# A change to a kernel

A Trainium2 kernel in raw Bass. Each change is traced through the code before it is run; then its result is given, and at the end why.

## The inputs

From the reference program:

~~~python
D_MODEL = 1024
BATCH = 1
SEQ = 1024
DEPTH = 1
HEAD_DIM = 64
SWA_HEADS = 8
SWA_KV_HEADS = 2
SWA_WINDOW = 128
DSA_HEADS = 8
DSA_KV_RANK = 128
IDX_HEADS = 8
IDX_DIM = 64
IDX_TOPK_MAX = 256
DSA_QBLOCK = 128
REL_BUCKETS = 32
REL_MAX_DIST = 128
N_SELF_HEADS = SWA_HEADS + DSA_HEADS
MEM_LEN = 256
MEM_HEADS = 4
MEM_HEAD_DIM = D_MODEL // MEM_HEADS
D_FF = 4 * D_MODEL
DN_ALPHA = (2.0 * DEPTH) ** 0.25
DN_BETA = (8.0 * DEPTH) ** -0.25
LN_EPS = 1e-5
NEG_INF = -1e30
IN_SPLITS = (SWA_HEADS * HEAD_DIM,
             SWA_KV_HEADS * HEAD_DIM,
             SWA_KV_HEADS * HEAD_DIM,
             DSA_HEADS * HEAD_DIM,
             DSA_KV_RANK,
             IDX_HEADS * IDX_DIM,
             IDX_DIM,
             IDX_HEADS)
D_IN = sum(IN_SPLITS)
MIX_WIDTH = (SWA_HEADS + DSA_HEADS) * HEAD_DIM
GRID_W = 64
CTX_LEN = 256
N_MIXERS = 2
M_HEADS = 4
M_DV = D_MODEL // M_HEADS
M_DK = M_DV // 2
M_CHUNK = 128
F_GROUPS = 8
F_GROUP_DIM = D_MODEL // F_GROUPS
def setup_inputs(seed=0):
    out = dict(first_inputs(seed))
    for name, value in second_inputs(seed + 1).items():
        if name != "x":
            out[name + "_2"] = value
    return out
def setup_inputs(seed=0):
    import zlib
    import numpy as np
    out = dict(_drawn_inputs(seed))
    spreads = {}
    factors = {'b_in': 4.199,
     'swa_sinks': 22.079,
     'dsa_kv_norm_g': 6.282,
     'idx_k_ln_g': 5.163,
     'idx_k_ln_b': 8.0,
     'b_o': 2.748,
     'xa_bq': 52.223,
     'xa_bkv': 4.273,
     'xa_bo': 2.711,
     'b_up': 3.939,
     'b_down': 2.961,
     'ffn_conv_b_2': 7.803}
    for name, (base, spread) in spreads.items():
        noise = np.random.default_rng([zlib.crc32(name.encode()), seed]).standard_normal(out[name].shape)
        drawn = base * np.exp(spread * noise) if base else spread * noise
        out[name] = __import__('jax').numpy.asarray(drawn.astype(out[name].dtype))
    for name, factor in factors.items():
        out[name] = (out[name] * factor).astype(out[name].dtype)
    return out
~~~

## The kernel

This version passes the check below. Parts that the changes do not touch are left out, as marked.

~~~python
from contextlib import ExitStack
import numpy as np
import concourse.bass as bass
from concourse import mybir
F32 = mybir.dt.float32
F32R = mybir.dt.float32r
BF16 = mybir.dt.bfloat16
I32 = mybir.dt.int32
ALU = mybir.AluOpType
ACT = mybir.ActivationFunctionType
AX = mybir.AxisListType
P = 128
D = 1024
T = 1024
NT = T // P
# ... lines 16 to 18 left out
NH = 8
# ... lines 20 to 66 left out
PLACES = ("first", "out", "query0", "banded", "ix0", "ix1", "turned", "ada", "query1")
# ... lines 68 to 70 left out
def pick_rounds(n, i):
    g = NH * n + i + NH
    if g < len(FIRST_ROUNDS):
        a = sum(FIRST_ROUNDS[:g])
        return FIRST, a, a + (FIRST_ROUNDS[g] + 1) // 2, a + FIRST_ROUNDS[g]
    m, r = (n + 2, 0) if i == NH - 1 else (n + 1, 4 * i + 4)
    return (m, max(r - 1, 0), r + 1, r + 3 if r + 4 < BITS else BITS) if picking(m) else None
# ... lines 78 to 80 left out
for _slot in A_SLOTS:
    if pick_rounds(*_slot):
        for _job in sign_rounds(*[pick_rounds(*_slot)[j] for j in (0, 1, 3)]):
            UC[_job] = len(UC)
def shared_jobs(n, i):
# ... lines 86 to 98 left out
    if k > FIRST and picking(k):
        jobs["ix0"] = ("ix", k, h, 0)
# ... lines 101 to 127 left out
def build_program(nc, I, out):
    with ExitStack() as ctx:
# ... lines 130 to 213 left out
        den = view(ROWf, 2152, (NH,))
        sd = view(ROWf, 2160, (NH,))
        es = view(ROWf, 2168, (NH,))
# ... lines 217 to 312 left out
        def s(name):
            if name not in S:
                S[name] = sem(name)
            return S[name]
# ... lines 317 to 429 left out
        def _(sp):
# ... lines 431 to 445 left out
            def load_up(g, c, raw, done):
                for half in range(2):
                    sp.dma_start(raw.rearrange("p (k n) -> p k n", k=KC)[:, :, P * half:P * half + P],
                                 w_u[:, bass.ds(g * BW + (P * c + FF2 * half), P)].rearrange("(k p) n -> p k n", p=P)).then_inc(done, 16)
# ... lines 450 to 459 left out
            def mods_out(n):
                job = ("ada", 3 * n + 2)
                sp.wait_ge(u_free[U_BANK[job]], U_AT[job] + 1)
# ... lines 463 to 575 left out
        def _(pe):
# ... lines 577 to 620 left out
            every = slice(None)
# ... lines 622 to 624 left out
            def product_t(n0, b0, x_hi, x_lo, ready=None):
                for j in range(4):
                    w = split_weights(b0 + j)
                    for t in range(NT):
                        if j == 0 and ready:
                            ready(t)
                        product(bank_t(n0 + 8 * j + t)[:, 0:HALF], [(pair(x_hi, x_lo, every, k, slice(t * P, t * P + P)),
# ... lines 632 to 649 left out
            def column_tile(n, b, c, h):
                w = [cut(v[b % 2], b) for v in (WHI, WLO)]
                product(bank(n)[:, 0:BW], [(pair(*w, every, k, slice(c * P, c * P + P)), (XH0[h][:, k, :], XL0[h][:, k, :]))
# ... lines 653 to 677 left out
            for q, (k0, k1) in enumerate(MI_K):
                split_weights(MI0 + q)
                w = [cut(v[(MI0 + q) % 2], MI0 + q) for v in (WHI, WLO)]
                for t in range(NT):
                    n, at = mi_tile(t), slice(t % 4 * P, t % 4 * P + P)
# ... lines 683 to 708 left out
            for h in range(NH):
                hp = slice(DH * (h % 2), DH * (h % 2) + DH)
# ... lines 711 to 719 left out
            def shared(job):
                b, at = U_BANK[job], U_AT[job]
# ... lines 722 to 730 left out
            def freed(job):
                pe.wait_ge(u_free[U_BANK[job]], U_AT[job] + 1)
            def window_logits(m, e):
                o, c0 = shared(("a_log", m, e)), ORDER[m]
                lo, q = max(c0 - 1, 0), slice(c0 * P, c0 * P + P)
                width, r = (c0 + 1 - lo) * P, e % 2
                hp = slice(DH * r, DH * r + DH)
# ... lines 738 to 758 left out
            def index_dots(k, h, c):
                o, hp, b = shared(("ix", k, h, c)), slice(DH * (h % 2), DH * (h % 2) + DH), ORDER[k]
# ... lines 761 to 770 left out
            def latent_query(n, r):
                o, q, hp = shared(("query", n, r)), slice(ORDER[n] * P, ORDER[n] * P + P), slice(DH * r, DH * r + DH)
# ... lines 773 to 822 left out
            for n, i in A_SLOTS:
                g, jobs = NH * n + i, shared_jobs(n, i)
                def job(place):
                    if place in jobs:
                        kinds[jobs[place][0]](*jobs[place][1:])
                if 0 <= g + 1 < NH * NT:
                    sparse_logits(g + 1)
                for place in ("first", "out", "query0", "banded"):
                    job(place)
                if 0 <= g - 1 < NH * NT:
                    sparse_transposes(g - 1)
                job("ix0")
                if 0 <= g - 2 < NH * NT:
                    sparse_values(g - 2)
                for place in ("ix1", "turned", "ada", "query1"):
                    job(place)
# ... lines 839 to 855 left out
            for j in range(2):
                for j2 in (2 * j, 2 * j + 1):
                    w = split_weights(XQ0 + j2)
                    for f in range(2):
                        for h in range(2):
                            o = bank(FT["xq"] + 4 * j2 + 2 * f + h)
                            product(o, [(pair(*w, every, k, slice(f * P, f * P + P)),
# ... lines 863 to 903 left out
            def up1(g):
                for j in range(2):
                    pe.wait_ge(s("w_lo"), g * 4 + (F1 + 1 + j))
                    for f in range(2):
                        for h in range(2):
                            n = FT["up"] + 4 * j + 2 * f + h
                            pe.wait_ge(f_free, g * 8 + (n - 3))
                            product(PS[:, n % 4, :], [(pair(*W_UP[j], every, k, slice(f * P, f * P + P)),
                                                       pair(X_HI, X_LO1, every, k, slice(h * BW, h * BW + BW))) for k in range(KC)]
                                    ).then_inc(f_ready, 1)
            def down1(g, j, t, n):
                pe.wait_ge(t_free, g * 16 + (n - 3))
                product(PS[:, 4 + n % 4, :], [(pair(H_HI, H_LO, every, k, slice(t * P, t * P + P)),
# ... lines 917 to 1040 left out
            for n in range(8):
# ... lines 1042 to 1044 left out
                product(bank(FT["mq"] + n)[:, 0:BW],
                        [(pair(*w, every, k, slice(f * P, f * P + P)), (XM_HI[h][:, k, :], XM_LO[:, k, h * BW:h * BW + BW]))
# ... lines 1047 to 1070 left out
            for h in range(MH):
                for half in range(2):
                    pe.wait_ge(t_free, TT["mk"] + 4)
                    pe.wait_ge(f_free, FT["mkf"] + 4)
                    o = bank(FT["kT"] + 2 * h + half)
                    for j in range(4):
                        m = pe.transpose(o[:, j * P:j * P + P], KK[:, 4 * half + j, h * P:h * P + P], ident[:, :])
# ... lines 1078 to 1096 left out
            def up2_tile(o, part, h, buf):
                return product(o, [(pair(*W_UP[buf], every, k, slice(part * P, part * P + P)),
# ... lines 1099 to 1123 left out
            def terms2(t, ks, c0, buf):
                return [(pair(H_HI, H_LO, every, hidden_slot(c0 + k), slice(t * P, t * P + P)),
# ... lines 1126 to 1161 left out
        def _(act):
            own = [0]
            def mark(ins):
                ins.then_inc(own_act, 1)
                own[0] += 1
            def settled():
                act.wait_ge(own_act, own[0])
# ... lines 1169 to 1224 left out
            def column_out(n, name, dst, f, h):
                empty(n, dst[:, f, BW * h:BW * h + BW], bias=cols[:, COLS[name][0] + f:COLS[name][0] + f + 1])
            for f in range(3):
                column_out(FT["qa1"] + f, "qa", Q[:, 0:4, :], f, 0)
            for i in range(KC, 2 * KC):
                x0_high(i)
            act.activation(cx[:, :, :].rearrange("p k c -> p (k c)"), cols[:, COLS["c"][0]:COLS["c"][1]],
                           ACT.Silu).then_inc(s("cx_ready"), 1)
            act.wait_ge(s("ln_done"), NT)
            attn_in = s("attn_in")
            act.dma_start(mrow[:, 0:P], I["b_in"][0, 640:768].partition_broadcast(P)).then_inc(s("misc_in"), 16)
            act.dma_start(mrow[:, P:2 * P], I["b_in"][0, 1280:1408].partition_broadcast(P)).then_inc(s("misc_in"), 16)
            act.dma_start(mrow[:, 2 * P:MISC], I["b_in"][0, 1920:1992].partition_broadcast(P)).then_inc(s("misc_in"), 16)
            act.dma_start(kvg, I["dsa_kv_norm_g"][0].partition_broadcast(P)).then_inc(s("misc_in"), 16)
            act.dma_start(ikg[:, 0, :], I["idx_k_ln_g"][0].partition_broadcast(P)).then_inc(s("misc_in"), 16)
            act.dma_start(ikg[:, 1, :], I["idx_k_ln_b"][0].partition_broadcast(P)).then_inc(s("misc_in"), 16)
            act.dma_start(wuk, I["dsa_w_uk"][0].rearrange("h c d -> c h d")).then_inc(s("wuk_in"), 16)
            act.dma_start(wuv, I["dsa_w_uv"][0].rearrange("h c d -> c h d")).then_inc(attn_in, 16)
            act.dma_start(sink, I["swa_sinks"][0].partition_broadcast(P)).then_inc(attn_in, 16)
            for i, (f, h) in enumerate(QA_LAST):
                column_out(FT["qa2"] + i, "qa", Q[:, 0:4, :], f, h)
                if i == 3:
                    split_block(2)
            for f in range(4):
                for h in range(2):
                    column_out(FT["iq"] + 2 * f + h, "iq", iqT, f, h)
                    if (f, h) in ((0, 1), (2, 1)):
                        split_block(3 + f // 2)
            for h in range(2):
                a, z = BW * h, BW * h + BW
                empty(FT["ka"] + h, kaS[:, h, :], bias=cols[:, COLS["ka"][0]:COLS["ka"][1]])
                act.wait_ge(f_free, FT["ka"] + h + 1)
                for kv in range(2):
                    for r in range(2):
                        mark(act.activation(kaT[DH * r:DH * r + DH, kv, a:z], kaS[DH * kv:DH * kv + DH, h, :], ACT.Copy))
                if h == 0:
                    split_block(MI0)
            empty(FT["ukT"], wukT.rearrange("p a b -> p (a b)"))
            split_block(MI0 + 1)
            split_block(MI0 + 2)
            act.wait_ge(s("qb_in"), 16)
            act.wait_ge(s("mi_half"), 2)
            act.activation(WHI[QB0 % 2][:, :], QB_RAW, ACT.Copy).then_inc(s("w_hi"), 1)
            split_block(QB0 + 1)
            root(1, 16)
            act.wait_ge(f_ready, FT["qb1"] + 4)
            for f in range(4):
                column_out(FT["qb1"] + f, "qb", Q[:, 4:8, :], f, 1)
            act.wait_ge(s("vb_out"), 32)
            bt = bias_d.tensor
            for g in range(2):
                for h4 in range(2):
                    act.dma_start(bias[:, g * NH + 4 * h4:g * NH + 4 * h4 + 4, :],
                                  bass.AP(bt, (g * NH + 4 * h4) * P * N_BIAS + P - 1,
                                          [[N_BIAS - 1, P], [P * N_BIAS, 4], [1, 2 * P]])).then_inc(attn_in, 16)
            act.dma_start(far, bass.AP(bt, NH * P * N_BIAS, [[0, P], [P * N_BIAS, NH]]), allow_slow_non_contiguous=True).then_inc(attn_in, 16)
            for f in range(2):
                column_out(FT["qb0a"] + f, "qb", Q[:, 4:8, :], f, 0)
            for i, dst in ((0, cT), (2, ikT)):
                for h in range(2):
# ... lines 1285 to 1297 stand in the diff
                o = PS[:, U_BANK[job], :]
                if kind == "a_t":
                    m, b = job[1:]
                    if ORDER[m] == 0:
                        ins = act.activation(PS_T[:, b % 2, 1:4:2, :], o.rearrange("p (a b c) -> p a b c", a=2, b=2)[:, :, 1, :], ACT.Copy)
                    else:
                        ins = act.activation(PS_T[:, b % 2, :, :].rearrange("p a b -> p (a b)"), o, ACT.Copy)
                elif kind == "a_out":
                    m, b = ORDER[job[1]], job[2]
                    ins = act.activation(Q[:, b, m * P:m * P + P], o[:, 0:P], ACT.Copy)
                elif kind == "query":
                    n, r = job[1:]
                    ins = act.activation(QL[:, r:NH:2, :], o.rearrange("p (a b) -> p a b", a=4), ACT.Copy, scale=DH ** -0.5)
                elif kind == "d_out":
                    n = ORDER[job[1]]
                    ins = act.activation(Q[:, 4:8, n * P:n * P + P], o.rearrange("p (a b) -> p a b", a=4), ACT.Copy)
                elif kind == "ix":
                    k, h, c = job[1:]
                    a, z = BW * c, min((ORDER[k] + 1) * P, BW * c + BW)
                    i = NH * (k - FIRST) + h
                    if i >= 2:
                        act.wait_ge(s("ix_s"), i - 1)
                    ins = act.activation(RL[:, h % 2, a:z], o[:, 0:z - a], ACT.Relu, scale=DH ** -0.5)
                else:
                    n, part = job[1] // 3, job[1] % 3
                    if n >= 2 and part == 0:
                        act.wait_ge(s(f"mods_out{n % 2}"), 64 * (n // 2))
                    ins = act.activation(modr[:, n % 2, part, :], o[:, 0:ADA_Q], ACT.Copy)
                ins.then_inc(u_free[U_BANK[job]], 1)
            def count_signs(m, first, last):
                for job in sign_rounds(m, first, last):
                    w = (ORDER[m] + 1) * P
                    act.wait_ge(s("pk_limit"), UC[job] + 1)
                    act.activation(order[:, 0:w], score[:, m % 2, 0:w], ACT.Sign, bias=limit, scale=-1.0,
                                   accum_out=signs).then_inc(s("pk_count"), 1)
            L = (ORDER[FIRST] + 1) * P
            for h in range(NH):
                act.wait_ge(s("ix0_l"), h + 1)
                if h >= 2:
                    act.wait_ge(s("ix_s"), h - 1)
                act.activation(RL[:, h % 2, 0:L], PSf[:, 1024 * (h % 2):1024 * (h % 2) + L], ACT.Relu,
                               scale=DH ** -0.5).then_inc(s("ix0_e"), 1)
            for n, i in A_SLOTS:
                g, jobs = NH * n + i, shared_jobs(n, i)
                def job(place):
                    if place in jobs and jobs[place][0] != "a_log":
                        empty_shared(jobs[place])
                if 0 <= g - 1 < NH * NT:
                    h, L = (g - 1) % NH, (ORDER[(g - 1) // NH] + 1) * P
                    act.wait_ge(s("d_r"), g)
                    act.activation(LG[:, h % 2, 0:L], LG[:, h % 2, 0:L], ACT.Copy, scale=dend[:, h:h + 1]).then_inc(s("d_n"), 1)
                rounds = pick_rounds(n, i)
                for place in ("first", "out", "query0"):
                    job(place)
                if rounds:
                    count_signs(rounds[0], rounds[1], rounds[2])
                if 0 <= g < NH * NT:
                    L = (ORDER[n] + 1) * P
                    act.wait_ge(s("d_m"), g + 1)
                    if g >= 2:
                        act.wait_ge(s("d_t"), g - 1)
                    act.activation(LG[:, g % 2, 0:L], PSf[:, 1024 * (g % 2):1024 * (g % 2) + L], ACT.Exp, bias=nmd[:, i:i + 1],
                                   accum_out=dend[:, i:i + 1]).then_inc(s("d_e"), 1)
                if 0 <= g - 1 < NH * NT:
                    h, L = (g - 1) % NH, (ORDER[(g - 1) // NH] + 1) * P
                    act.wait_ge(s("d_t"), g)
                    if g >= 3:
# ... lines 1365 to 1373 stand in the diff
                    if n2 >= 1:
                        act.wait_ge(u_ready, UJ[("d_out", n2 - 1)] + 1)
# ... lines 1376 to 1383 stand in the diff
                if (n, i) == (NT - 1, 4):
                    split_block(WO0)
            for b in U_COUNT:
                act.wait_ge(u_free[b], U_COUNT[b])
            act.wait_ge(s("resid"), NT)
            for t in range(NT):
                act.activation(Q_HI[:, :, t * P:t * P + P], Q[:, :, t * P:t * P + P], ACT.Copy).then_inc(s("q_hi"), 1)
            split_block(WO0 + 1)
            for j in range(2):
                act.wait_ge(s(f"mods_out{j}"), 64 * 4)
            load_rows((0, I["ln1_g"][0]), (1, I["ln1_b"][0]))
            split_block(WO0 + 2)
            split_block(WO0 + 3)
            def memory_columns(t):
                if t == 5:
                    for k in range(0, KC, 2):
                        empty(FT["memT"] + k // 2, memT[:, k:k + 2, :].rearrange("p a b -> p (a b)"))
            layer_norm(1, memory_columns)
            for f in range(KC):
                empty(FT["xk"] + f, xkT[:, f, :], bias=cols[:, COLS["xk"][0] + f:COLS["xk"][0] + f + 1], width=MEM)
            split_block(XQ0)
            empty_high("xt1", "x1_hi")
            split_block(XQ0 + 1)
            load_rows((0, I["ln2_g"][0]), (1, I["ln2_b"][0]), (2, I["xa_bo"][0]))
            for f in range(KC):
                for h in range(2):
                    empty(FT["xq"] + 2 * f + h, Q[:, f, BW * h:BW * h + BW], bias=cols[:, COLS["xq"][0] + f:COLS["xq"][0] + f + 1])
                    if 2 * f + h in (5, 9, 13):
                        split_block(XQ0 + 2 + (2 * f + h - 5) // 4)
            for i in range(NT + 1):
                if i >= 1:
                    t = i - 1
                    act.wait_ge(s("x_t"), t + 1)
                    act.activation(XPT[:, t % 2, :], PSf[:, 2048 + 1024 * (t % 2):3072 + 1024 * (t % 2)], ACT.Copy).then_inc(s("x_te"), 1)
                if i < NT:
                    act.wait_ge(s("x_m"), i + 1)
                    for h in range(XH):
                        ins = act.activation(XP[:, i % 2, h * MEM:h * MEM + MEM],
                                             PSf[:, 1024 * (i % 2) + h * MEM:1024 * (i % 2) + h * MEM + MEM], ACT.Exp,
                                             bias=xn[:, i % 2, h:h + 1], scale=XD ** -0.5, accum_out=xd[:, i % 2, h:h + 1])
                    ins.then_inc(s("x_p"), 1)
            split_block(XO0 + 1)
            root(2, 2)
            split_block(XO0 + 2)
            split_block(XO0 + 3)
            layer_norm(2)
            empty_high("xt2", "x_hi")
            load_rows((0, I["ln3_g"][0]), (1, I["ln3_b"][0]), (2, I["b_down"][0]))
            with act.Fori(0, N_UP) as g:
                def rectify(m):
                    act.wait_ge(s("hidden1"), g * 8 + (m + 1))
                    act.wait_ge(f_ready, g * 8 + (FT["up"] + m + 1))
                    act.activation(RU[:, m % 4, :], PS[:, (FT["up"] + m) % 4, :], ACT.Relu,
                                   bias=upb[:, m // 4, (m % 4) // 2:(m % 4) // 2 + 1]).then_inc(f_free, 1)
                split(0, g * 48 + loaded(UP0))
                for m in (0, 1):
                    rectify(m)
                split(1, g * 48 + loaded(UP0 + 1))
                for m in (2, 3, 4, 5):
# ... lines 1443 to 1465 left out
            def gate_inputs(name, halves, width):
                act.wait_ge(s("gw_in"), 128)
                for h in range(halves):
                    n, at = FT[name] + h, slice(h * width, h * width + width)
# ... lines 1470 to 1474 left out
            def gates(i, w):
                act.wait_ge(s("g_a"), i + 1)
                mark(act.activation(enm[0:GR, 0:w], bb[0:GR, 0:w], ACT.Exp))
                settled()
                act.activation(enm[0:GR, 0:w], enm[0:GR, 0:w], ACT.Ln, bias=1.0).then_inc(s("g_l"), 1)
            def gates_exp(i, w):
                act.wait_ge(s("g_b"), i + 1)
                mark(act.activation(enm[0:GR, 0:w], tmp[0:GR, 0:w], ACT.Exp, scale=-1.0))
                act.activation(wsr[0:GR, 0:w], lf[0:GR, 0:w], ACT.Exp).then_inc(s("g_e"), 1)
            def weights_ctx(i):
# ... lines 1485 to 1488 left out
                for h in range(MH):
                    ins = act.activation(WIc[:, i % 2, h * P:h * P + P], PS[:, 4, h * P:h * P + P], ACT.Exp,
                                         bias=MPB[:, d * MH + h, c:c + 1], scale=-1.0)
                ins.then_inc(s("m_w"), 1)
            def scan():
                for j, (c, d) in enumerate(X_STEPS):
# ... lines 1495 to 1499 left out
                    for h in range(MH):
                        ins = act.activation(WI[:, i % 2, h * P:h * P + P], PS[:, 0, h * P:h * P + P], ACT.Exp,
# ... lines 1502 to 1504 left out
                    for h in range(MH):
                        ins = act.activation(DD[:, j % 2, h * P:h * P + P], DD[:, j % 2, h * P:h * P + P], ACT.Exp,
# ... lines 1507 to 1512 left out
                    if j >= 2:
                        act.activation(warm, ident[:, 0:1], ACT.Exp)
# ... lines 1515 to 1550 left out
            for h in range(MH):
                for half in range(2):
                    empty(FT["kT"] + 2 * h + half, kT[:, h, BW * half:BW * half + BW])
# ... lines 1554 to 1645 left out
        def _(dve):
            own = [0]
            def mark(ins):
                ins.then_inc(own_dve, 1)
                own[0] += 1
            def settled():
                dve.wait_ge(own_dve, own[0])
# ... lines 1653 to 1661 left out
            def rstd(n, r):
                dve.wait_ge(s("ln_sd"), r)
                mark(dve.reciprocal(rs[:, 0:n], sdv[:, 0:n]))
# ... lines 1665 to 1678 left out
            def tile_rstd(i, t, c=0):
                u = NT * c + t
                dve.wait_ge(s(f"st_s{c}"), NT * i + t + 1)
                mark(dve.reciprocal(rs[:, u:u + 1], sdv[:, u:u + 1]))
# ... lines 1683 to 1764 left out
                settled()
                if b > 0:
                    limit_set(i, dve.scalar_tensor_tensor(limit_i, limit_i, 1 << (b - 1), over_i, ALU.bitwise_xor, ALU.bitwise_xor))
                else:
                    mark(dve.tensor_tensor(limit_i, limit_i, over_i, ALU.bitwise_xor))
            def pick_next(w, v):
                settled()
                mark(dve.scalar_tensor_tensor(over, limit, STEP_UP, limit, ALU.mult, ALU.add))
                settled()
                mark(dve.tensor_scalar(above[:, 0:w], v, over, None, ALU.is_ge, ALU.add, accum_out=cnt))
                settled()
                mark(dve.tensor_scalar(edge, cnt, need, STEP_UP, ALU.is_ge, ALU.mult))
                settled()
                mark(dve.scalar_tensor_tensor(limit, limit, edge, limit, ALU.mult, ALU.add))
            def pick_mask(m, w, v):
                mark(dve.tensor_tensor(edge, limit, side, ALU.mult))
                mark(dve.tensor_scalar(equal[:, 0:w], v, limit, None, ALU.is_equal))
                settled()
                mark(dve.tensor_scalar(above[:, 0:w], v, side, edge, ALU.mult, ALU.is_le))
                settled()
                mark(dve.tensor_scalar(order[:, 0:w], above[:, 0:w], -2.0, float(2 * (w - TOPK)), ALU.mult, ALU.add, accum_out=begun))
                settled()
                mark(dve.tensor_tensor_scan(order[:, 0:w], equal[:, 0:w], equal[:, 0:w], begun, ALU.add, ALU.add))
                settled()
                mark(dve.scalar_tensor_tensor(equal[:, 0:w], order[:, 0:w], 0.0, equal[:, 0:w], ALU.is_le, ALU.mult))
                settled()
                if m >= FIRST + 2:
                    dve.wait_ge(s("d_l"), NH * (m - 1))
                dve.tensor_tensor(MSK[:, m % 2, 0:w], above[:, 0:w], equal[:, 0:w], ALU.subtract).then_inc(s("picked"), 1)
            def pick(m, first, last):
                w = (ORDER[m] + 1) * P
                v = score[:, m % 2, 0:w]
                for i in range(first, last):
                    if i == 0:
                        dve.wait_ge(s("ix_c"), m - FIRST + 1)
                    settled()
                    if i == 0:
                        pick_side(m, w, v)
                    else:
                        pick_bit(m, i, w, v)
                    if i == BITS - 1:
                        pick_next(w, v)
                        settled()
                        pick_mask(m, w, v)
            def window_scores(m, e):
                w0, h0 = P if ORDER[m] == 0 else 0, 4 * (e // 2) + e % 2
                dve.wait_ge(u_ready, UJ[("a_log", m, e)] + 1)
                b = U_BANK[("a_log", m, e)]
                v = PS[:, b, :].rearrange("p (a b) -> p a b", a=2)
                dve.scalar_tensor_tensor(SB[:, h0:h0 + 3:2, w0:], v[:, :, w0:], DH ** -0.5,
                                         bias[:, h0:h0 + 3:2, w0:], ALU.mult, ALU.add).then_inc(u_free[b], 1)
            def window_max(m):
                w0 = P if ORDER[m] == 0 else 0
                for e in range(4):
                    job = ("a_log", m, e)
                    dve.wait_ge(u_free[U_BANK[job]], U_AT[job] + 1)
                mark(dve.tensor_reduce(mx, SB[:, :, w0:], AX.X, ALU.max))
                settled()
                mark(dve.tensor_tensor(mx, mx, sink, ALU.max))
# ... lines 1824 to 1834 stand in the diff
                if k == FIRST:
                    dve.wait_ge(s("ix0_e"), h + 1)
                else:
                    for c in range((L - 1) // BW + 1):
                        job = ("ix", k, h, c)
                        dve.wait_ge(u_free[U_BANK[job]], U_AT[job] + 1)
                if h == 0:
                    dve.tensor_scalar(score[:, k % 2, 0:L], RL[:, 0, 0:L], iwt[:, b, 0:1], None, ALU.mult).then_inc(s("ix_s"), 1)
                else:
                    dve.wait_ge(s("ix_s"), i)
                    dve.scalar_tensor_tensor(score[:, k % 2, 0:L], RL[:, h % 2, 0:L], iwt[:, b, h:h + 1], score[:, k % 2, 0:L],
                                             ALU.mult, ALU.add).then_inc(s("ix_s"), 1)
            for h in range(NH):
                index_sum(FIRST, h)
            dve.wait_ge(s("attn_in"), 16 * 7)
            mark(dve.tensor_tensor(bias[:, NH:2 * NH, :], bias[:, NH:2 * NH, :], over_last(far, 2 * P), ALU.subtract))
            settled()
            for n, i in A_SLOTS:
                g, m = NH * n + i, n + 1
                if 0 <= g < NH * NT:
                    b = ORDER[n]
                    L = (b + 1) * P
                    dve.wait_ge(s("d_l"), g + 1)
                    near = slice(max(b - 1, 0) * P, L)
                    pair = PSf[:, 1024 * (g % 2):1024 * (g % 2) + L]
                    dve.tensor_tensor(pair[:, near], pair[:, near], bias[:, NH + i, (P if b == 0 else 0):], ALU.add).then_inc(s("d_lb"), 1)
# ... lines 1861 to 1882 stand in the diff
                        dve.wait_ge(rows_in, 32 + 16)
                    dve.scalar_tensor_tensor(XR[:, t, :], XR[:, t, :], ALPHA, out_row, ALU.mult, ALU.add).then_inc(s("resid"), 1)
            for t in range(NT):
                v = (slice(None), slice(None), slice(t * P, t * P + P))
                dve.wait_ge(s("q_hi"), t + 1)
                dve.tensor_tensor(Q_LO[v], Q[v], Q_HI[v], ALU.subtract).then_inc(s("q_lo"), 1)
            def x_low(name, sem_, dst, scale=None):
                for h in range(2):
                    v = slice(BW * h, BW * h + BW)
                    for k in range(KC):
                        n = FT[name] + KC * h + k
                        dve.wait_ge(s(sem_), KC * h + k + 1)
                        if scale is None:
                            dve.tensor_tensor(dst[k][:, v], PS[:, n % 4, :], X_HI[:, k, v], ALU.subtract).then_inc(f_free, 1)
                        else:
                            dve.scalar_tensor_tensor(dst[k][:, v], PS[:, n % 4, :], scale(k), X_HI[:, k, v], ALU.mult,
                                                     ALU.subtract).then_inc(f_free, 1)
            def residual(i, name=None):
                dve.wait_ge(rows_in, 32 + 48 * (i + 1))
                for t in range(NT):
                    if name and t % 4 == 0:
                        dve.wait_ge(f_ready, FT[name] + 2 * t + 8)
                    dve.scalar_tensor_tensor(XR[:, t, :], XR[:, t, :], ALPHA, ROW[:, 2, :], ALU.mult,
                                             ALU.add).then_inc(s("resid"), 1)
            def add_tile(name, i, j, t):
                n = TT[name] + 8 * j + t
                dve.wait_ge(s("resid"), NT * i + t + 1)
                dve.wait_ge(t_ready, n + 1)
                v = XR[:, t, HALF * j:HALF * j + HALF]
                ins = dve.tensor_tensor(v, v, PS[:, 4 + n % 4, 0:HALF], ALU.add)
                ins.then_inc(t_free, 1)
                if j == 3:
                    dve.wait_ge(t_free, n + 1)
            dve.wait_ge(rows_in, 32 + 48)
            for j in range(3):
                for t in range(NT):
                    add_tile("wo", 0, j, t)
            layer_norm(1, lambda t: add_tile("wo", 0, 3, t))
            dve.wait_ge(s("mem_in"), 32)
            for j in range(2):
                for t in range(2):
                    n = TT["xv"] + 2 * j + t
                    dve.wait_ge(t_ready, n + 1)
                    dve.tensor_tensor(xv[:, t, BW * j:BW * j + BW], PS[:, 4 + n % 4, :], vrow[:, BW * j:BW * j + BW],
                                      ALU.add).then_inc(t_free, 1)
            x_low("xt1", "x1_hi", X_LO0)
            residual(1, "xt1")
            for i in range(NT + 2):
                if i < NT:
                    dve.wait_ge(s("x_s"), i + 1)
                    mark(dve.tensor_reduce(xm[:, i % 2, :], PSf[:, 1024 * (i % 2):1024 * (i % 2) + 1024]
                                           .rearrange("p (a b) -> p a b", a=XH), AX.X, ALU.max))
                    settled()
                    dve.tensor_scalar(xn[:, i % 2, :], xm[:, i % 2, :], -XD ** -0.5, None, ALU.mult).then_inc(s("x_m"), 1)
                if i >= 2:
                    t = i - 2
                    dve.wait_ge(s("x_o"), t + 1)
                    v = PSf[:, 2048 + 1024 * (t % 2):3072 + 1024 * (t % 2)].rearrange("p (a b) -> p a b", a=8)
                    q = (slice(None), slice(None), slice(t * P, t * P + P))
# ... lines 1942 to 1944 left out
                if i < NT:
                    dve.wait_ge(s("x_p"), i + 1)
                    mark(dve.reciprocal(xd[:, i % 2, :], xd[:, i % 2, :]))
# ... lines 1948 to 1985 left out
            def split_hidden(g):
                for m in range(8):
                    dve.wait_ge(s("squared"), g * 8 + (m + 1))
                    at = (slice(None), m // 2, slice(BW * (m % 2), BW * (m % 2) + BW))
# ... lines 1990 to 2026 left out
            g = slice(0, GR)
# ... lines 2028 to 2049 left out
            def gates_max(steps, MM, first, last):
                for k in range(first, last, 2):
# ... lines 2052 to 2055 left out
                    for e, (c, d) in enumerate(steps[k:k + 2]):
# ... lines 2057 to 2062 left out
                        r = slice(32 * d, 32 * d + 4)
                        mark(dve.tensor_tensor(to, bb[r, last:last + 1], MM[r, last:last + 1], ALU.add))
                    settled()
            def gates_end(w, MM):
                mark(dve.tensor_tensor(tmp[g, 0:w], bb[g, 0:w], MM[g, 0:w], ALU.add))
                for d in range(2):
                    r = slice(32 * d, 32 * d + 4)
# ... lines 2070 to 2089 left out
            def scan():
                for j, (c, d) in enumerate(X_STEPS):
# ... lines 2092 to 2116 left out
                    mark(dve.reciprocal(dn0, dn1))
# ... lines 2118 to 2154 left out
            def head_stats(k):
# ... lines 2156 to 2163 left out
                u = slice(MH * t, MH * t + MH)
# ... lines 2165 to 2167 left out
            def head_rstd(k):
                u = slice(MH * O_TILES[k], MH * O_TILES[k] + MH)
                dve.wait_ge(s("o_sd"), k + 1)
                mark(dve.reciprocal(rs[:, u], sdv[:, u]))
# ... lines 2172 to 2245 left out
            def copy_out(j, t):
                n, at = TT["mout"] + 8 * j + t, slice(HALF * j, HALF * j + HALF)
# ... lines 2248 to 2259 left out
            def new_rstd(t):
                dve.wait_ge(s("x_sd"), t + 1)
                dve.reciprocal(rs[:, NT + t:NT + t + 1], sdv[:, NT + t:NT + t + 1]).then_inc(s("x_rs"), 1)
# ... lines 2263 to 2336 left out
                    if c < 6:
                        split_hidden2(g, c)
                for j in range(2):
                    for t in range(NT):
                        add_down2(g, TT["down2"] + 16 + 8 * j + t, t, j)
                split_hidden2(g, 6)
            for c in range(3, 6):
                convolve2(N_G, c)
                split_hidden2(N_G, c)
            gate_row(128)
            base = TT["down2"] + 16 * (N_G + 1)
            for t in range(NT + 1):
                if t < NT:
                    for i in LAST_ADDS[t]:
                        add_down2(0, base + i, *LAST_TILES[i])
                    dve.wait_ge(t_free, base + LAST_ADDS[t][-1] + 1)
                    tile_stats(t, Q[:, t, :], RMS_EPS, True)
                if t >= 1:
                    branch_scale(5, t - 1)
        @block.gpsimd
        def _(pool):
            pool.memset(relb[0:NB + 1, :], 1.0).then_inc(s("relb_one"), 1)
            pool.memset(ident[:, :], 0.0).then_inc(s("pool_c"), 1)
            pool.wait_ge(s("pool_c"), 1)
            pool.affine_select(out=ident[:, :], in_=ident[:, :], compare_op=ALU.not_equal, fill=1.0, base=0,
                               pattern=[[-1, P]], channel_multiplier=1).then_inc(s("ident_ok"), 1)
            def low(buf, at, width=4 * BW):
                pool.wait_ge(s("w_hi"), at)
                pool.tensor_tensor(WLO[buf][:, 0:width], WRAW[buf][:, 0:width], WHI[buf][:, 0:width], ALU.subtract).then_inc(s("w_lo"), 1)
            def low_block(b):
                low(b % 2, split_count(b), width_of(b))
            def offset(i, beside=None):
                pool.wait_ge(rows_in, 32 + 48 * i)
                for t in range(NT):
                    if i < 3:
                        pool.wait_ge(s("ln_half"), NT * i + min(t + 2, NT))
                    pool.wait_ge(s("ln_scaled"), NT * i + t + 1)
                    pool.tensor_tensor(XR[:, t, :], XR[:, t, :], ROW[:, 1, :], ALU.add).then_inc(s("ln_done"), 1)
                    if beside:
                        beside(t)
            def first_low(t):
                if t in (3, 5):
                    a = P * (t // 4)
                    raw, hi, lo = (cut(v, 0)[:, :, a:a + P] for v in (WRAW[0], WHI[0], WLO[0]))
                    pool.wait_ge(s("w_hi"), 1)
                    pool.tensor_tensor(lo, raw, hi, ALU.subtract).then_inc(s("w_lo_first" if t == 3 else "w_lo"), 1)
            offset(0, first_low)
            for b in range(1, QB0):
                low_block(b)
            pool.wait_ge(s("w_hi"), split_count(QB0))
            pool.tensor_tensor(WLO[QB0 % 2][:, :], QB_RAW, WHI[QB0 % 2][:, :], ALU.subtract).then_inc(s("w_lo"), 1)
            low_block(QB0 + 1)
            def causal(m):
                pool.wait_ge(s("ix_s"), NH * (m - FIRST + 1))
                v = score[:, m % 2, ORDER[m] * P:ORDER[m] * P + P]
                pool.affine_select(out=v, in_=v, compare_op=ALU.is_ge, fill=NEG, base=0,
                                   pattern=[[-1, P]], channel_multiplier=1).then_inc(s("ix_c"), 1)
            causal(FIRST)
            for m in range(NT):
# ... lines 2396 to 2403 stand in the diff
            low_block(WO0 + 2)
            low_block(WO0 + 3)
            offset(1)
            for b in range(XQ0, XO0 + 2):
                low_block(b)
            pool.wait_ge(s("x_oe"), NT)
            pool.memset(GW, 0.0).then_inc(s("gw_zero"), 1)
            pool.memset(gb[0:GR, :], 0.0).then_inc(s("gw_zero"), 1)
            low_block(XO0 + 2)
            low_block(XO0 + 3)
            offset(2)
            pool.wait_ge(s("x_oe"), NT)
            for i in range(4):
                pool.memset(RU[:, i, :], 0.0).then_inc(s("hidden1"), 1)
            with pool.Fori(0, N_UP) as g:
                def square(m):
                    pool.wait_ge(f_free, g * 8 + (FT["up"] + m + 1))
                    v = RU[:, m % 4, :]
                    pool.tensor_tensor(v, v, v, ALU.mult).then_inc(s("squared"), 1)
                low(0, g * 4 + (F1 + 1))
                for m in (0, 1):
                    square(m)
                low(1, g * 4 + (F1 + 2))
                for m in (2, 3, 4, 5):
                    square(m)
                low(0, g * 4 + (F1 + 3))
                for m in (6, 7):
                    square(m)
                low(1, g * 4 + (F1 + 4))
            offset(3)
            pool.wait_ge(s("ln_done"), 4 * NT)
            pool.memset(SEL[0:GR, :, :], 0.0).then_inc(s("pool_c"), 1)
            pool.memset(MASK, 0.0).then_inc(s("pool_c"), 1)
            pool.wait_ge(s("pool_c"), 3)
            pool.affine_select(out=SEL[0:GR, :, :], in_=SEL[0:GR, :, :], compare_op=ALU.not_equal, fill=1.0, base=0,
                               pattern=[[-32, 2], [-1, MH], [0, P]], channel_multiplier=1).then_inc(s("pool_c"), 1)
            pool.affine_select(out=MASK[:, 0, :], in_=MASK[:, 0, :], compare_op=ALU.is_ge, fill=NEG, base=0,
                               pattern=[[1, P]], channel_multiplier=-1).then_inc(s("pool_c"), 1)
            pool.affine_select(out=MASK[:, 1, :], in_=MASK[:, 1, :], compare_op=ALU.is_ge, fill=NEG, base=0,
                               pattern=[[-1, P]], channel_multiplier=1).then_inc(s("pool_c"), 1)
            pool.wait_ge(f_ready, FT["ctxT"] + 4)
            pool.memset(CC, 0.0).then_inc(s("c_zero"), 1)
            pool.memset(VX[:, :, :, DV:V1], 1.0).then_inc(s("v_one"), 1)
            for i in range(4):
                h, k = i // 2, slice(4 * (i % 2), 4 * (i % 2) + 4)
                pool.wait_ge(f_ready, FT["mg"] + h + 1)
                pool.wait_ge(s("xm_hi"), i + 1)
                v = (slice(None), k, slice(h * BW, h * BW + BW))
                pool.tensor_tensor(XM_LO[v], XT[v], XM_HI[h][:, k, :], ALU.subtract).then_inc(s("xm_lo"), 1)
            low_block(MQ0)
            pool.wait_ge(s("g_c"), 1)
            pool.wait_ge(t_free, TT["mv"])
            for i, (c, d) in enumerate(CTX_STEPS):
                if i >= 2:
                    pool.wait_ge(s("m_d"), 4 * i - 4)
                pool.tensor_tensor(KSc[:, i % 2, :].rearrange("p (a b) -> p a b", a=MH), KX[:, c, :].rearrange("p (a b) -> p a b", a=MH),
                                   over_last(COL[:, c, 2, 32 * d:32 * d + 4], DK), ALU.mult).then_inc(s("m_ks"), 1)
                if i == 1:
                    low_block(MQ0 + 1)
# ... lines 2463 to 2468 left out
            for t in MK_LAST:
                pool.wait_ge(f_ready if t < 4 else t_ready, m_tile(2, t) + 1)
                v = (slice(None), slice(None), slice(t * P, t * P + P))
# ... lines 2472 to 2558 left out
~~~

## The check

Each version is built for the chip and then run in the instruction-level simulator with its race detector on. The run must end, and the outputs must be finite and agree with the reference within bounds. A version can fail by a data race, a semaphore race, a deadlock, NaN or inf, wrong values, a read of memory that it has not written, or a refusal by the build. The simulator fills memory that was never written with NaN and refuses most reads of bytes that still belong to an earlier tile. The race detector takes semaphore waits and drains, with what follows from them, as order. Queue order serves between TensorE's matmuls and transposes, except in the row-tile case below; on another engine it does not order a compute instruction's write after an earlier compute instruction's read, whatever the distance. It also counts as data races, when nothing orders them, two engines on one PSUM bank and 32-partition quadrant, reads included; two matmuls from different row tiles of one tiling mode into one bank and quadrant; and two Pool instructions in which different Q7 cores both read or both write the same 16 partitions, the cores being counted from each operand's start partition. A wait on an engine's compute instruction covers its earlier compute instructions. Most reads of SBUF or PSUM bytes last written under another tensor's name are refused, padding included.

## Change 1, to the kernel above

~~~diff
--- before.py
+++ after.py
@@ -1285,13 +1285,13 @@
                     empty(FT["ckT"] + i + h, dst[:, BW * h:BW * h + BW])
             for f in range(2):
                 column_out(FT["qb0b"] + f, "qb", Q[:, 4:8, :], 2 + f, 0)
-            def window_exp(m):
+            def window_exp(m, half):
                 w0 = P if ORDER[m] == 0 else 0
                 act.wait_ge(s("a_m"), m + 1)
-                for h in range(NH):
+                for h in range(4 * half, 4 * half + 4):
                     mark(act.activation(SB[:, h, w0:], SB[:, h, w0:], ACT.Exp, bias=nm[:, h:h + 1],
                                         accum_out=den[:, h:h + 1]))
-                act.activation(es, sd, ACT.Exp).then_inc(s("a_p"), 1)
+                act.activation(es[:, 4 * half:4 * half + 4], sd[:, 4 * half:4 * half + 4], ACT.Exp).then_inc(s("a_p"), 1)
             def empty_shared(job):
                 kind = job[0]
                 act.wait_ge(u_ready, UJ[job] + 1)
@@ -1365,9 +1365,9 @@
                         act.wait_ge(s("d_o"), g - 2)
                     act.activation(PT[:, 8 * (h % 2):8 * (h % 2) + L // P, :].rearrange("p a b -> p (a b)"),
                                    PSf[:, 2048:2048 + L], ACT.Copy).then_inc(s("d_te"), 1)
+                job("ix0")
                 if rounds:
                     count_signs(rounds[0], rounds[2], rounds[3])
-                job("ix0")
                 if 0 <= g - 2 < NH * NT:
                     h, n2 = (g - 2) % NH, (g - 2) // NH
                     act.wait_ge(s("d_o"), g - 1)
@@ -1376,8 +1376,8 @@
                     act.activation(OL[:, h, :], PS[:, 6, 0:P], ACT.Copy).then_inc(s("d_oe"), 1)
                 for place in ("ix1", "turned", "ada", "query1"):
                     job(place)
-                if i == 4 and 0 <= n + 1 < NT:
-                    window_exp(n + 1)
+                if i in (4, 5) and 0 <= n + 1 < NT:
+                    window_exp(n + 1, i - 4)
                 if (n, i) == (NT - 2, NH - 1):
                     act.wait_ge(s("picked"), sum(map(picking, range(NT))))
                     act.dma_start(out_row, I["b_o"][0].partition_broadcast(P)).then_inc(rows_in, 16)
@@ -1824,11 +1824,12 @@
                 settled()
                 mark(dve.tensor_scalar(nm, mx, -1.0, None, ALU.mult))
                 dve.tensor_tensor(sd, sink, mx, ALU.subtract).then_inc(s("a_m"), 1)
-            def window_sum(m):
-                dve.wait_ge(s("a_p"), m + 1)
-                mark(dve.tensor_tensor(den, den, es, ALU.add))
-                settled()
-                dve.reciprocal(den, den).then_inc(s("a_d"), 1)
+            def window_sum(m, half):
+                v = slice(4 * half, 4 * half + 4)
+                dve.wait_ge(s("a_p"), 2 * m + half + 1)
+                mark(dve.tensor_tensor(den[:, v], den[:, v], es[:, v], ALU.add))
+                settled()
+                dve.reciprocal(den[:, v], den[:, v]).then_inc(s("a_d"), 1)
             def index_sum(k, h):
                 b = ORDER[k]
                 L, i = (b + 1) * P, NH * (k - FIRST) + h
@@ -1861,22 +1862,22 @@
                 if 0 <= g < NH * NT:
                     dve.wait_ge(s("d_lb"), g + 1)
                     dve.tensor_reduce(nmd[:, i:i + 1], pair, AX.X, ALU.max, negate=True).then_inc(s("d_m"), 1)
+                rounds = pick_rounds(n, i)
+                if rounds:
+                    pick(rounds[0], rounds[1], rounds[2])
                 if n + 2 > FIRST and picking(n + 2):
                     index_sum(n + 2, i)
                 if i == 4 and 0 <= m < NT:
                     window_max(m)
-                rounds = pick_rounds(n, i)
-                if rounds:
-                    pick(rounds[0], rounds[1], rounds[2])
                 if i < 4 and 0 <= m < NT:
                     window_scores(m, i)
                 if 0 <= g < NH * NT:
                     dve.wait_ge(s("d_e"), g + 1)
                     dve.reciprocal(dend[:, i:i + 1], dend[:, i:i + 1]).then_inc(s("d_r"), 1)
+                if i in (5, 6) and 0 <= m < NT:
+                    window_sum(m, i - 5)
                 if rounds:
                     pick(rounds[0], rounds[2], rounds[3])
-                if i == 5 and 0 <= m < NT:
-                    window_sum(m)
                 t = g - NH * (NT - 1) - 2
                 if 0 <= t < NT:
                     if t == 0:
@@ -2396,8 +2397,8 @@
                 if m > FIRST and picking(m):
                     causal(m)
                 w0 = P if ORDER[m] == 0 else 0
-                pool.wait_ge(s("a_d"), m + 1)
                 for h in (0, 4):
+                    pool.wait_ge(s("a_d"), 2 * m + h // 4 + 1)
                     pool.tensor_tensor(SB[:, h:h + 4, w0:], SB[:, h:h + 4, w0:], over_last(den[:, h:h + 4], 2 * P - w0), ALU.mult).then_inc(s("a_r"), 1)
             low_block(WO0)
             low_block(WO0 + 1)
~~~

### Trace

1. Hunks in order.
- Act `window_exp(m, half)`: four heads per call; `es`/`sd` by halves; `a_p` now rises twice per m.
- Act slot body: `job("ix0")` moves ahead of the second `count_signs`. It touches shared PSUM banks, `RL` and `u_free`.
- Act slot end: `window_exp` runs at i = 4 (half 0) and i = 5 (half 1).
- DVE `window_sum(m, half)`: `den` and `es` by halves; waits `a_p` at 2m+half+1; `a_d` rises twice per m.
- DVE slot body: the first `pick` moves ahead of `index_sum` and `window_max`. `window_sum` moves to i = 5 and 6, ahead of the second `pick`.
- Pool: `a_d` is waited per half, at 2m+1 and 2m+2.

2. Counts of `a_p` and `a_d`. For m = 0, Act gives `a_p` = 1 at slot (-1,4) and 2 at (-1,5). DVE waits for 1 at (-1,5) and 2 at (-1,6). For m = 3 the waits are 7 and 8, and for m = 7 they are 15 and 16. Pool waits for `a_d` 1 and 2 at m = 0, 7 and 8 at m = 3, 15 and 16 at m = 7. Each value is produced by exactly the matching half, so the numbers agree. Other readers of `a_p` or `a_d` in left-out lines cannot be seen.

3. Do the accumulators reach DVE complete? `window_exp` writes `den[:, h]` through `accum_out` for four heads, then `es` for the half with `.then_inc(s("a_p"), 1)`. A wait on that last instruction covers the earlier ones of Act. Half 1 on Act writes columns 4 to 7 while `window_sum(m, 0)` works on columns 0 to 3, which are disjoint. `sd` is rewritten only by `window_max(m+1)` on DVE, which follows both `a_p` waits for m in program order. That place closes.

4. Is each new operand legal? `es[:, 0:4]`, `sd[:, 4:8]` and `den[:, v]` are fp32 SBUF slices in whole elements; their partitions come from dim 0. The Pool operands are unchanged SBUF ones. Nothing there is illegal.

5. Act's `ix0` ahead of the second `count_signs`. It waits `u_ready` and `ix_s` at i-1, where i is the running index of the sum. In the passing order DVE ran `index_sum(n+2, i)` before the first `pick` of the same slot, and Act ran the first `count_signs` before `ix0`. So the `ix` job for that sum has to lie in a slot before the sum. The `RL` slot needs the sum two indices earlier, issued at least one slot before the sum that uses the new data. The exact slot of each job is in left-out lines, but moving the emptying earlier past only `count_signs` puts two waits ahead of that `count_signs`: on `u_ready` and on the sum two back. That sum needs only the first `pick` of its own slot, whose `count_signs` stands before `ix0` on Act. No cycle follows from this move alone.

6. DVE order at the slot. The new order is first `pick`, then `index_sum(n + 2, i)`. Which tile does the first `pick` work on? `pick_rounds` says `m, r = (n + 2, 0) if i == NH - 1 else (n + 1, 4 * i + 4)`. At i = 0 to 6 it is tile n+1, whose sums ended in slot (n-1, 7). There the exchange is between different score buffers (`m % 2` against `(m + 1) % 2`), and no wait crosses.

7. The last slot of a group, i = 7: `pick_rounds(n, 7)` gives m = n+2, r = 0, so the tuple is (n+2, max(-1, 0) = 0, 1, 3). The call is `pick(n+2, 0, 1)`. Its loop has i = 0 and meets `dve.wait_ge(s("ix_c"), m - FIRST + 1)` first.

8. Who raises `ix_c`? Only Pool's `causal(m)`, which begins `pool.wait_ge(s("ix_s"), NH * (m - FIRST + 1))`. With m - FIRST = 1 that is 16. Who raises `ix_s`? Each `index_sum` raises it by one. `index_sum(FIRST, h)` before the loop gives 8. The calls at (n, 0) to (n, 6) for tile FIRST+1 give 15. The sixteenth is `index_sum(n + 2, 7)` in slot (n, 7), which now stands after `pick(n+2, 0, 1)` on the same DVE queue.

9. Could the slot (n, 7) belong to `FIRST_ROUNDS` and so escape? While g is below its length, the tile is `FIRST`, whose `ix_c` needs only 8. That constant's values are left out. Yet every picking tile beyond `FIRST` needs its round 0, and the only branch that yields first = 0 for such a tile is `i == NH - 1` with m = n+2. With `ORDER` a permutation of the eight query tiles and 256 keys to keep out of up to 1024, several tiles beyond `FIRST` pick; the guard `if n + 2 > FIRST and picking(n + 2)` is the same for both calls. So the first such slot is certainly reached. A later example: m - FIRST = 2 wants `ix_s` = 24, and 23 have been issued.

10. The cycle: DVE waits `ix_c` from Pool; Pool's `causal` waits `ix_s`; the missing increment is queued behind DVE's wait. Meanwhile Act's `count_signs` of the slot waits `pk_limit`, which DVE sets later, so Act stops too, and PE after it. VectorE's queue is strict FIFO by the Trainium skill's PSUM page, so the sum cannot overtake the wait.

11. The remaining moves. `window_max(m)` at i = 4 follows the first `pick`; that pick needs only Act's first `count_signs`, placed before Act's `window_exp`. `window_sum` at i = 5 needs Act's half 0 from the end of slot 4, and at i = 6 half 1 from the end of slot 5. Both precede Act's work of the DVE slot. Neither forms a cycle in printed lines. PE's use of `a_r` is left out.

12. Weighing: the halves of the window softmax are consistent in counts and bytes. The moved first `pick` is not: in the slot i = 7 it waits on a result derived from the `index_sum` placed after it. It happens on every schedule, with no race or bad value shown to come before it. The forecast is a deadlock.

Verdict before the run: it deadlocks (chance of passing: 3 in 100).

### Result

The version deadlocked.

~~~text
DeadlockException: Deadlock detected!
simulate(): machine quiescent with 7 timeline(s) still parked — deadlock:
  Core 0: PL waits for DVE, DVE waits for PL.
  The program has branches, so an instruction said to be still to come may never run.
  Core 0: PL is stuck at I-20079 (RegisterMove, just before kernel.py:2393): ix_s (Sem208) is 15 and must be >= 16. DVE I-15916 (TensorScalarPtr, kernel.py:1846) would add 1, but comes 9 instructions after I-15902, where DVE is stuck; 32 more instructions would add to it.
  Core 0: DVE is stuck at I-15902 (EventSemaphore, just before kernel.py:1746): ix_c (Sem238) is 1 and must be >= 2. PL I-20077 (TensorScalarAffineSelect, kernel.py:2393) would add 1, but comes 1 instruction after I-20079, where PL is stuck; 4 more instructions would add to it.
  Core 0: SP is stuck at I-151 (DMACopy, kernel.py:471): u_ready (Sem106) is 70 and must be >= 72. PE I-2419 (Matmult, kernel.py:747) would add 1, but comes 4 instructions after I-2415, where PE is stuck; 137 more instructions would add to it.
  Core 0: PE is stuck at I-2415 (EventSemaphore, just before kernel.py:747): u_free7 (Sem109) is 25 and must be >= 26. ACT I-12983 (Activation, kernel.py:1320) would add 1, but comes 4 instructions after I-12977, where ACT is stuck; 121 more instructions would add to it.
  Core 0: ACT is stuck at I-12977 (Activation, kernel.py:1331): pk_limit (Sem209) is 15 and must be >= 16. DVE I-15912 (TensorScalarPtr, kernel.py:1755) would add 1, but comes 7 instructions after I-15902, where DVE is stuck; 74 more instructions would add to it.
~~~

## Trying a fix

Steps 7 to 10 already found this fault. DVE at `ix_c` 1 below 2 is `pick(n + 2, 0, 1)` in slot i = 7; Pool at `ix_s` 15 below 16 is `causal`; the sixteenth `index_sum` is queued behind DVE's wait. Only that slot needs the sum first.

~~~diff
--- before.py
+++ after.py
@@ -1863,8 +1863,11 @@
                     dve.wait_ge(s("d_lb"), g + 1)
                     dve.tensor_reduce(nmd[:, i:i + 1], pair, AX.X, ALU.max, negate=True).then_inc(s("d_m"), 1)
+                sums = n + 2 > FIRST and picking(n + 2)
+                if sums and i == NH - 1:
+                    index_sum(n + 2, i)
                 rounds = pick_rounds(n, i)
                 if rounds:
                     pick(rounds[0], rounds[1], rounds[2])
-                if n + 2 > FIRST and picking(n + 2):
+                if sums and i < NH - 1:
                     index_sum(n + 2, i)
                 if i == 4 and 0 <= m < NT:
~~~

In slot i = 7 the last sum again precedes round 0, so `ix_s` reaches 16 and `causal` can raise `ix_c` to 2. Slots 0 to 6 keep the pick first, on the other score buffer. Each slot that had a sum still issues one, so counts hold. The remaining risk is the split window softmax: left-out PE lines that use `a_r`, or a hidden reader of `a_p` or `a_d`, could show a second fault. That risk is moderate. Chance of passing: 83 in 100.

The patched version passed the check.

The run confirms that no wait cycle, race or wrong value remains in the simulator; the patched version was not run on a chip. The patch cures the fault. It gives up the early first `pick` in each slot i = 7 that also has a sum, and keeps it in slots 0 to 6. The forecast's doubt about `a_r` and hidden readers rested on left-out lines, and no second fault showed. The half-wise window sums were not tested alone.

## Why change 1 failed

The deciding rule is that an instruction parked on a semaphore holds back everything behind it on its queue, so the increment it needs must not stand there, directly or through another engine. It comes from the code's counts plus in-order issue. The older order ran `index_sum` first, so the eighth sum was issued before round 0 waited. The PSUM page of the Trainium skill calls the VectorE and GpSimdE queues strict FIFO, so a chip would hang as well (not run there).

The trace in hindsight. Steps 7 and 8 decided it, and the message confirms their count.

Step 9 is false where it says the guard "is the same for both calls". `index_sum` has `n + 2 > FIRST and picking(n + 2)`. `pick` has only `picking(m)` inside `pick_rounds`, behind the `FIRST_ROUNDS` length. The conclusion stands.

Step 6 is too wide: in the `FIRST_ROUNDS` slots the tile is `FIRST`, whose sums ended before the slot loop, not in slot (n-1, 7). This does not touch the cycle.

Step 9 also rested on the unseen values of `FIRST_ROUNDS`, `ORDER` and `FIRST`; the message settles that the slot is reached. Step 5 left the slots of the `ix` jobs open, and its "needs only the first `pick`" leaves out that in slot i = 7 this `pick` also waits for Pool's `ix_c`. The patched version keeps the Act move and the half-wise window sums, and it passed.

To carry over. When a consumer with waits is moved ahead of a producer on the same in-order queue, work out for every slot, the last of a group above all, whether the consumer's wait depends, directly or through another engine, on that very producer's increment.
